# A change to a kernel

A Trainium2 kernel in raw Bass. Each change is traced through the code before it is run; then its result is given, and at the end why.

## The inputs

From the reference program:

~~~python
D_MODEL = 1024
BATCH = 1
SEQ = 512
DEPTH = 1
DEC_BATCH = 8
DEC_SEQ = 8
PAST_LEN = 2048
PAGE_SIZE = 128
SSM_WIDTH = D_MODEL // 2
SSM_GROUP = 16
SSM_GROUPS = SSM_WIDTH // SSM_GROUP
SSM_STATE = 64
DT_MIN = 0.001
DT_MAX = 0.1
SWA_HEADS = 8
SWA_KV_HEADS = 2
SWA_REP = SWA_HEADS // SWA_KV_HEADS
SWA_HEAD_DIM = 64
SWA_WIDTH = SWA_HEADS * SWA_HEAD_DIM
SWA_KV_WIDTH = SWA_KV_HEADS * SWA_HEAD_DIM
WINDOW = 128
REL_BUCKETS = 32
REL_MAX_DIST = 128
MEM_TOKENS = 256
MEM_HEADS = 4
MEM_HEAD_DIM = 128
MEM_WIDTH = MEM_HEADS * MEM_HEAD_DIM
N_BRANCHES = 3
IN_SPLITS = (SSM_WIDTH, SWA_WIDTH, SWA_KV_WIDTH, SWA_KV_WIDTH, MEM_WIDTH)
IN_COLS = sum(IN_SPLITS) + N_BRANCHES * D_MODEL
N_EXPERT_GROUPS = 4
EXPERTS_PER_GROUP = 8
N_EXPERTS = N_EXPERT_GROUPS * EXPERTS_PER_GROUP
TOP_K_IN_GROUP = 2
D_EXPERT = D_MODEL // 4
EPS = 1e-6
NEG_INF = -1e30
kernel_name = 'hybrid_s5_swa_sink_memx_hmoe_step'
~~~

The reference program's inputs, by name, type and shape:

~~~text
x_prompt: float32 [1, 512, 1024]
x_sample: float32 [8, 8, 1024]
cache_swa_k: float32 [1, 8, 128, 2, 64]
cache_swa_v: float32 [1, 8, 128, 2, 64]
state_ssm_re: float32 [1, 8, 32, 64]
state_ssm_im: float32 [1, 8, 32, 64]
cache_mem_k: float32 [1, 8, 256, 4, 128]
cache_mem_v: float32 [1, 8, 256, 4, 128]
mem_prompt: float32 [1, 256, 1024]
norm1_g: float32 [1, 1024]
w_in: float32 [1, 1024, 4864]
lam_re: float32 [1, 32, 64]
lam_im: float32 [1, 32, 64]
log_dt: float32 [1, 32]
bm_re: float32 [1, 32, 64, 16]
bm_im: float32 [1, 32, 64, 16]
cm_re: float32 [1, 32, 16, 64]
cm_im: float32 [1, 32, 16, 64]
d_skip: float32 [1, 512]
w_glu: float32 [1, 512, 512]
b_glu: float32 [1, 512]
sinks: float32 [1, 8]
rel_table: float32 [32, 8]
mem_norm_g: float32 [1, 1024]
w_mem_kv: float32 [1, 1024, 1024]
w_br_ssm: float32 [1, 512, 1024]
w_br_swa: float32 [1, 512, 1024]
w_br_mem: float32 [1, 512, 1024]
w_out: float32 [1, 1024, 1024]
norm2_g: float32 [1, 1024]
w_rg: float32 [1, 1024, 4]
b_rg: float32 [1, 4]
w_rexp: float32 [1, 1024, 32]
b_rexp: float32 [1, 32]
w_e_gate: float32 [1, 32, 1024, 256]
w_e_up: float32 [1, 32, 1024, 256]
w_e_down: float32 [1, 32, 256, 1024]
final_norm_g: float32 [1024]
~~~

## The kernel

This version passes the check below. Parts that the changes do not touch are left out, as marked.

~~~python
from contextlib import ExitStack
import concourse.bass as bass
from concourse import mybir
F32 = mybir.dt.float32
F32R = mybir.dt.float32r
U32 = mybir.dt.uint32
I32 = mybir.dt.int32
ALU = mybir.AluOpType
ACT = mybir.ActivationFunctionType
AX = mybir.AxisListType.X
P = 128
D = 1024
KT = D // P
NP_, NB, NQ = 512, 8, 8
T = NP_ + NB * NQ
TT = 5
ROWS = [128, 128, 128, 128, 64]
WROWS, WTOK = [64, 128, 128, 128, 128], [512, 0, 128, 256, 384]
# ... lines 19 to 26 left out
NE, DE = 32, 256
PAIRS = 2 * T
RB = 64
OVER = 20
BLK = NE + OVER
NPAIR, NPAIR_ALL = NE // 2, BLK // 2
NOROW = 4096
WB = 2048
NBLOCKS = 34
RING = 4
# ... lines 37 to 39 left out
O_W = 0
O_X = 8192
O_TH = 12800
O_Z = 17408
O_O = 19712
O_H = O_Z
# ... lines 46 to 49 left out
O_RS, O_EPS, O_KTS = 30784, 30800, 30816
O_ID = 31360
O_ONE = 31488
O_SM = 31616
O_PW = 32640
O_A = 34368
WORDS = 53136
REGIONS = [(0, O_TH), (O_TH, O_Z), (O_Z, O_A), (O_A, WORDS)]
S_LR, S_LI, S_LD, S_G1, S_GM, S_BG, S_DS, S_SK, S_SS = 0, 32, 64, 96, 104, 112, 116, 148, 156
N_SMALL = 158
S_T = 160
# ... lines 61 to 63 left out
A_VT, A_Y, A_UC, A_TAIL = O_A, O_A + 4096, O_A + 8704, O_A + 12800
# ... lines 65 to 68 left out
A_ZERO = A_TAIL + 5184
# ... lines 70 to 78 left out
A_WG = O_A
# ... lines 80 to 91 left out
M_G2, M_WR, M_BR, M_GT = O_TH, O_TH + 2048, O_TH + 2368, O_TH + 2408
M_R = O_TH + 2416
M_XG, M_XGT = 22528, 24576
M_THE, M_HID, M_HT, M_YO = 26624, 27136, 27648, 28160
M_IDX = 30208
M_JUNK = O_A + 14400
M_GF = M_XG
A_GL = A_TAIL
SLOTS_E = [O_A + 2048 * j for j in (5, 6)] + [O_W + 2048 * ((NBLOCKS - 1) % RING), O_SM]
SLOTS_E += [a for b in range(4) for a in (raw_at(NBLOCKS - 4 + b), HI_AT["w", b])]
SLOTS_E += [O_A + 14336, O_A + 16384, O_X, O_X + 2048, O_TH]
NSLOT = len(SLOTS_E)
assert max(SLOTS_E) + 2048 <= WORDS and O_X + 4096 <= O_TH
def plan_chunks():
# ... lines 106 to 113 stand in the diff
N_MAIN = 6 * NPAIR
N_CONST = 372
_at = [M_R]
# ... lines 117 to 119 left out
R_TRI, R_IOTA, R_GRP, R_PF = _take(128), _take(64), _take(32), _take(20)
R_LG, R_GM, R_IX = _take(40 * TT), _take(8 * TT), _take(8 * TT)
R_GX, R_GE, R_EP, R_EM, R_ED = _take(TT), _take(4 * TT), _take(32), _take(8 * TT), _take(TT)
# ... lines 123 to 135 stand in the diff
    jobs += [f"VT{i}" for i in range(4)] + [f"U{i}" for i in range(4)] + [f"B{i}" for i in range(4)]
    jobs += [f"g0{d}" for d in range(8)] + [f"qm{m}" for m in range(4)] + [f"Y{i}" for i in range(4)]
    jobs += [f"g{j}" for j in range(EARLY)]
# ... lines 139 to 142 left out
    for i in range(n + 1):
# ... lines 144 to 147 left out
        jobs += [f"T{i}"] if i < n else []
    jobs += pieces_at(n + 1)
    jobs += ["w00", "w20"]
# ... lines 151 to 157 stand in the diff
PIECES += [f"p{j}" for j in range(EARLY)]
for _j in range(EARLY, 16):
    PIECES += [f"p{_j}"] + (["p5"] if _j == 4 else []) + ([f"g{_j + 3}a", f"g{_j + 3}b"] if _j + 3 < 16 else [])
PIECES.pop(len(PIECES) - 1 - PIECES[::-1].index("p5"))
FILL = [1, 1, 1, 1, 1, 1, 1, 1, 1, 1, 2, 2, 4, 4, 4, 4]
def pieces_at(step):
    first = sum(FILL[:step])
# ... lines 165 to 183 left out
def build(nc, small, ssm, h0, xT, x, memT, mem, wstream, wexp, bias, sbias, skT, sv, mkT, mv, cache_k, cache_v,
# ... lines 185 to 189 left out
    y_d = nc.dram_tensor("expert_rows", [PAIRS, D], F32)
# ... lines 191 to 197 left out
    with ExitStack() as ctx:
        def sem(name):
            return ctx.enter_context(nc.semaphore(name))
        ps = [ctx.enter_context(nc.psum_tensor(f"ps{i}", [P, 1024], F32)) for i in range(4)]
        def view(tensors, off, dims, p0=0, pn=P):
            i = next(i for i, (_, end) in enumerate(REGIONS) if off < end) if isinstance(off, int) else 3
            start, end = REGIONS[i]
# ... lines 205 to 207 left out
        def at(off, *dims, p0=0, pn=P):
            return view(sb, off, dims, p0, pn)
        def r32(off, n):
            return view(sr, off, ((1, n),))
        def pat(i, off, *dims, p0=0, pn=P):
            return bass.AP(ps[i], p0 * 1024 + off, [[1024, pn]] + [[s, n] for s, n in dims])
        ident = at(O_ID, (1, 128))
        ps_ready = sem("ps_ready")
        ps_free = [sem(f"ps_free{i}") for i in range(4)]
        vec_step, act_step = sem("vec_step"), sem("act_step")
        w_ready = [sem(f"w_ready{i}") for i in range(RING)]
        w_used = sem("w_used")
        ld = {n: sem("ld_" + n) for n in ("small", "ssm", "const", "h0", "memT", "mem", "bias", "samp", "svn", "uc", "T",
                                          "rows", "wr", "gf")}
# ... lines 222 to 233 stand in the diff
        qm_sb, memn, memsq, mkv_sb, kmT_sb, thg_sb, zz_ready = (sem(n) for n in (
            "qm_sb", "memn", "memsq", "mkv_sb", "kmT_sb", "thg_sb", "zz_ready"))
        qz_ready, sel_ready = sem("qz_ready"), sem("sel_ready")
        stat_ready, exp_ready, p_ready, pt_ready, o_sb = (sem(n) for n in (
            "stat_ready", "exp_ready", "p_ready", "pt_ready", "o_sb"))
        ld_kv = [sem(f"ld_kv{i}") for i in range(4)]
        gate_sb, gate_used, h_ready = sem("gate_sb"), sem("gate_used"), sem("h_ready")
        ss2, rt_ready, x2_ready, x2T_sb, gate_d, gate_e, m_onehot, oh_ready, idx_ready = (
# ... lines 242 to 248 stand in the diff
        x2_out = [sem(f"x2_out{i}") for i in range(2)]
        ew_ready = [sem(f"ew_ready{i}") for i in range(NSLOT)]
        ew_used = sem("ew_used")
        xg_ready = [sem(f"xg_ready{i}") for i in range(2)]
        y_sent = [sem(f"y_sent{i}") for i in range(2)]
# ... lines 254 to 259 stand in the diff
            return J[job] % 4
        def filled(eng, job):
            eng.wait_ge(ps_ready, J[job] + 1)
        def free_count(job):
            return J[job] // 4 + 1
        def wait_pos(eng, sem_, count):
            if count > 0:
                eng.wait_ge(sem_, count)
        def gate_slot(j):
            return O_UG + j * T if j < EARLY else O_PW + (j % 3) * T
        def overflow(eng):
            eng.wait_ge(idx_ready, 2)
            return eng.value_load(at(M_IDX + 256 + OVER, (1, 1), pn=1).bitcast(I32), min_val=0, max_val=OVER)
        class Chain:
            def __init__(self, eng, step):
                self.eng, self.step, self.count, self.last = eng, step, {}, None
            def do(self, ins, to=None, value=None):
                to = self.step if to is None else to
                ins.then_inc(to, 1)
                self.count[id(to)] = self.count.get(id(to), 0) + 1
                self.last = (to, self.count[id(to)] if value is None else value)
            def free(self, ins, job):
                self.do(ins, ps_free[pair(job)], free_count(job))
            def settle(self):
                self.eng.wait_ge(*self.last)
        @block.sync
        def _(sp):
# ... lines 287 to 315 left out
            for n in range(3):
                if n == 2:
                    sp.wait_ge(w_used, NBLOCKS - 4)
                chunk(n, 2 * CHUNKS[n][1] + CHUNKS[n][3])
            sp.wait_ge(gate_used, 16)
            chunk(3, 2 * CHUNKS[3][1] + CHUNKS[3][3])
            for b in range(4):
                sp.wait_ge(w_used, NBLOCKS - 3 + b)
                for n in range(4 + 2 * b, 6 + 2 * b):
                    chunk(n, 2 * CHUNKS[n][1] + CHUNKS[n][3])
            sp.wait_ge(ss2, TT)
            for n in range(12, 14):
                chunk(n, 2 * CHUNKS[n][1] + CHUNKS[n][3])
# ... lines 329 to 354 stand in the diff
                sp.dma_start(out_y[WTOK[t]:WTOK[t] + R, :], at(O_H + t * D, (1, D), pn=R)).then_inc(y_st, 16)
            sp.wait_ge(y_st, 16 * TT)
        @block.tensor
        def _(pe):
            blocks_taken = [0]
            def take(job):
                if J[job] >= 4:
                    pe.wait_ge(ps_free[pair(job)], J[job] // 4)
# ... lines 363 to 372 left out
            def mm(*a, **kw):
                return signed(nc.tensor.matmul(*a, **kw))
# ... lines 375 to 378 left out
            def turn_tile(*a):
                return signed(nc.tensor.transpose(*a))
# ... lines 381 to 433 left out
            side_by_side("kv4", O_XG, [(w, 128), (w + 128, 128)]).then_inc(ps_ready, 1)
            owed.append((w_used, 1))
            pe.wait_ge(ld["const"], 16)
# ... lines 437 to 441 left out
            last.then_inc(ps_ready, 1)
            for m in range(4):
                if m % 2 == 0:
                    w = weights()
# ... lines 446 to 452 stand in the diff
                    g = 4 * i + n
# ... lines 454 to 460 stand in the diff
                    last = turn_tile(pat(pair(f"VT{i}"), n * 128, (1, 128)),
                                               at(O_O + (8 * i + n) * 128, (1, 128)), ident)
                last.then_inc(ps_ready, 1)
            for i in range(4):
# ... lines 465 to 470 left out
                last.then_inc(ps_ready, 1)
# ... lines 472 to 642 left out
            def piece(name):
# ... lines 644 to 650 left out
                if kind == "g":
                    half = "ab".index(name[-1])
# ... lines 653 to 745 left out
            for t in range(1, TT):
                for b in range(4):
                    job = f"w{b}{t}"
                    take(job)
                    if t == 1:
                        pe.wait_ge(lo_ready, LOWS.index(("w", b)) + 1)
# ... lines 752 to 754 left out
                    last.then_inc(ps_ready, 1)
# ... lines 756 to 760 left out
                            table(t - 2)
# ... lines 762 to 782 stand in the diff
                last.then_inc(xt_ps, 1)
            def gate_up(i, h):
                if h == 0:
                    pe.wait_ge(xT_sb, i + 1)
# ... lines 787 to 793 left out
                if h == 0:
                    last.then_inc(ew_used, 2)
                else:
                    last.then_inc(gu_ps, 1)
                    owed.append((ew_used, 2))
            def turn_hidden(i):
                pe.wait_ge(hid_ready, i + 1)
                wait_pos(pe, hT_sb, i)
                for c in range(2):
                    last = turn_tile(pat(2, c * 128, (1, 128)), at(M_HID + (i % 2) * 256 + c * 128, (1, 128)), ident)
                last.then_inc(hT_ps, 1)
            def down(i):
                pe.wait_ge(hT_sb, i + 1)
                wait_pos(pe, y_copied, i)
                w = [weights_of(("d", i, 0, x)) for x in range(2)]
                for half in range(2):
                    for c in range(2):
                        for x in range(2):
                            last = mm(pat(3, half * 512, (1, 512), p0=RB * x, pn=RB),
                                      at(M_HT + (i % 2) * 256 + c * 128 + RB * x, (1, RB)),
# ... lines 814 to 839 stand in the diff
                        R = WROWS[n % TT]
                        last = mm(pat(2, 512, (1, OVER // 2), p0=RB * x, pn=RB), at(R_TM + n * RB, (1, RB), pn=R),
# ... lines 842 to 847 stand in the diff
            fn = nc.scalar.activation
            for i in range(4):
                act.dma_start(at(O_XG + i * 2 * T, (1, 2 * T)), xT[:, i * 2 * T:(i + 1) * 2 * T]).then_inc(ld_xT[i], 16)
# ... lines 851 to 861 stand in the diff
                wait_pos(act, x_sq, t)
                fn(at(A_Y, (1, D)), at(A_XR[t], (1, D)), ACT.Square, accum_out=at(O_RS + t, (1, 1))).then_inc(x_sq, 1)
            act.wait_ge(x_sq, TT)
            fn(at(O_RS, (1, TT)), at(O_RS, (1, TT)), ACT.Sqrt, scale=1.0 / D, bias=at(O_EPS, (1, 1))).then_inc(root_ready, 1)
            def copy_out(job, dst, src, to, **kw):
# ... lines 867 to 869 left out
                act.sem_inc(to, 1)
# ... lines 871 to 1020 left out
            def gate_half(name):
                j, half = int(name[1:-1]), "ab".index(name[-1])
# ... lines 1023 to 1105 left out
            for t in range(TT):
# ... lines 1107 to 1115 left out
                ss = at(R_SS + t, (1, 1), pn=R)
# ... lines 1117 to 1125 left out
            fn(at(R_ED, (1, 5)), at(R_ED, (1, 5)), ACT.Exp).then_inc(gate_e, 1)
            def rows_turned(i):
                act.wait_ge(xt_ps, i + 1)
                wait_pos(act, gu_ps, i - 1)
                fn(at(M_XGT + (i % 2) * 1024, (1, 1024)), pat(0, 0, (1, 1024)), ACT.Copy).then_inc(xT_sb, 1)
            def hidden_turned(i):
                act.wait_ge(hT_ps, i + 1)
                wait_pos(act, y_ps, i - 1)
                fn(at(M_HT + (i % 2) * 256, (1, 256)), pat(2, 0, (1, 256)), ACT.Copy).then_inc(hT_sb, 1)
            def gate(i):
                act.wait_ge(gu_ps, i + 1)
# ... lines 1137 to 1150 stand in the diff
                pairs(NPAIR, NPAIR_ALL)
            fn(at(R_SS + 15, (1, 1)), at(O_EPS, (1, 1)), ACT.Sqrt)
            for t in range(TT):
# ... lines 1154 to 1160 stand in the diff
        def _(dve):
            c = Chain(dve, vec_step)
            v = nc.vector
            def sm(k, n=32, p0=0, pn=P):
                return at(O_SM + S_T + 32 * k, (1, n), p0=p0, pn=pn)
            def op(ins, settle=True):
# ... lines 1167 to 1177 stand in the diff
                    dve.wait_ge(ld_xT[kt // 2], 16)
# ... lines 1179 to 1185 stand in the diff
            op(v.tensor_scalar(sm(8), sm(8), MAGIC, None, ALU.subtract))
            for part in (TWO_PI_A, TWO_PI_B, TWO_PI_C):
# ... lines 1188 to 1194 left out
            dve.wait_ge(ld["const"], 16)
            for t in range(TT):
                R = ROWS[t]
                op(v.tensor_scalar(at(O_DG + t * 128, (1, R), pn=R), at(O_ID, (1, R), pn=R), at(O_RS + t, (1, 1), pn=R), None,
# ... lines 1199 to 1206 stand in the diff
            op(v.memset(pw(pr, 0), 1.0), False)
            op(v.memset(pw(pi, 0), 0.0), False)
# ... lines 1209 to 1242 left out
            for kt in range(KT):
                ins = v.tensor_tensor(at(O_X + kt * T, (1, T)), at(O_XG + kt * T, (1, T)), pat(pair("rsb"), 0, (1, T)), ALU.mult)
# ... lines 1245 to 1257 left out
            tmp = O_Z
# ... lines 1259 to 1266 left out
            for hf in range(2):
# ... lines 1268 to 1271 left out
                                   ALU.mult), False)
                op(v.tensor_tensor(at(tmp, *dims), at(c2 + g0 * CH, (CH, 16), (0, 9), (1, CH)),
# ... lines 1274 to 1280 stand in the diff
            filled(dve, "kv4")
            for hf in range(2):
# ... lines 1283 to 1285 left out
                                   at(Q1 + 7 * 32 + g0, (1, 16), (-32, L), (0, CH)), ALU.mult), False)
                op(v.tensor_tensor(at(tmp, *dims), at(bi_ + g0 * CH, (CH, 16), (0, L), (1, CH)),
# ... lines 1288 to 1294 stand in the diff
            dve.wait_ge(ld["const"], 16)
            op(v.tensor_tensor(at(tmp, (CH, G), (1, CH), pn=CH), at(O_ID, (0, G), (1, CH), pn=CH),
                               at(O_SM + S_DS, (1, G), (0, CH), pn=CH), ALU.mult))
# ... lines 1298 to 1391 left out
            ins = v.scalar_tensor_tensor(at(O_Z, (1, 4 * T)), at(A_THG, (1, 4 * T)), 1.0, at(O_Z, (1, 4 * T)), ALU.add, ALU.mult)
# ... lines 1393 to 1396 left out
            def maxima(n):
# ... lines 1398 to 1402 left out
                if kind in ("w", "ws"):
# ... lines 1404 to 1411 left out
                    else:
# ... lines 1413 to 1415 left out
                        for kv in range(2):
                            ins = v.scalar_tensor_tensor(at(sc + kv * 512, (256, 2), (1, keys)),
# ... lines 1418 to 1551 left out
            n5 = TT
# ... lines 1553 to 1572 left out
            def inverse_norm(t):
                ss = at(R_SS + t, (1, 1), pn=WROWS[t])
# ... lines 1575 to 1590 left out
            def choose(t):
                R, lg, gm, ix = WROWS[t], R_LG + 40 * t, R_GM + 8 * t, R_IX + 8 * t
                em, gx, mk = R_EM + 8 * t, R_GX + t, R_MK + 32 * t
# ... lines 1594 to 1615 left out
                if t:
                    ins = v.tensor_tensor(mc, at(R_MC + 32 * (t - 1), (1, 32)), at(R_M + 32 * t, (1, 32)), ALU.add)
# ... lines 1618 to 1620 left out
            def place_rows(t):
                R, mk = WROWS[t], R_MK + 32 * t
                filled(dve, f"rk{t}")
                c.free(v.tensor_tensor(at(R_TM, (32, 2), (1, 32), pn=R), at(mk, (32 * n5, 2), (1, 32), pn=R),
                                       pat(pair(f"rk{t}"), 0, (0, 2), (1, 32), pn=R), ALU.mult), f"rk{t}")
                c.settle()
# ... lines 1627 to 1632 stand in the diff
                if t == 0:
                    c.free(v.tensor_scalar(tb, part, -1.0, float(NOROW), ALU.mult, ALU.add), f"tb{t}")
# ... lines 1635 to 1653 left out
            for t in range(1, TT):
# ... lines 1655 to 1658 left out
                choose(t - 1)
# ... lines 1660 to 1673 stand in the diff
            cnt, nb, inc, ovo = R_CNT, R_NB, R_NB + 32, R_NB + 64
            filled(dve, "cnt")
            c.free(v.tensor_copy(at(cnt, (1, 32)), pat(pair("cnt"), 0, (1, 32))), "cnt")
# ... lines 1677 to 1697 left out
            def hidden(i):
# ... lines 1699 to 1703 left out
                wait_pos(dve, hT_ps, i - 1)
# ... lines 1705 to 1717 stand in the diff
            with dve.If(overflow(dve) > 0):
                ra, ob, fl, ov = (at(o, (1, 10)) for o in (R_RA, R_OB, R_FL, R_OV))
                op(v.tensor_tensor(at(R_TM, (32, 10), (1, 32)), at(R_MK, (32, 10), (1, 32)), at(ovo, (0, 10), (1, 32)), ALU.mult))
# ... lines 1721 to 1729 left out
                c.do(v.tensor_tensor(at(R_TM, (RB, 10), (1, RB)), at(R_IOTA, (0, 10), (1, RB)), at(R_RA, (1, 10), (0, RB)),
                                     ALU.is_equal), oh2_ready)
# ... lines 1732 to 1746 stand in the diff
                ss = at(R_SS + 8 + t, (1, 1), pn=R)
                dve.wait_ge(rootf, t + 1)
                if t == 0:
                    dve.wait_ge(ld["gf"], 16)
# ... lines 1751 to 1758 left out
        def _(pool):
            stores = [0]
# ... lines 1761 to 1767 stand in the diff
                R = ROWS[t]
# ... lines 1769 to 1771 left out
            pool.dma_start(at(A_UC, (1, 4096), pn=NC), u_d[:, :].rearrange("(c j) f -> c (j f)", j=L)).then_inc(ld["uc"], 16)
# ... lines 1773 to 1821 left out
            pool.dma_start(at(M_G2, (1, D)), bass.AP(rows.tensor, rows.offset, [[0, P], [1, D]])).then_inc(ld["rows"], 16)
            pool.dma_start(at(M_WR, (1, 368)), wr).then_inc(ld["wr"], 16)
            pool.dma_start(at(R_TRI, (1, N_CONST - 128)), const[:, 128:N_CONST]).then_inc(ld["rows"], 16)
# ... lines 1825 to 1833 stand in the diff
                    nc.gpsimd.tensor_tensor(at(M_X2, (1, D), pn=R), at(O_H + t * D, (1, D), pn=R), at(M_G2, (1, D), pn=R),
# ... lines 1835 to 1840 stand in the diff
            pool.wait_ge(xg_clear, 1)
            def gather(i):
                wait_pos(pool, xt_ps, i - 1)
                pool.indirect_dma_start(
# ... lines 1845 to 1871 stand in the diff
    return w.reshape(-1, P, w.shape[1]).transpose(1, 0, 2).reshape(P, -1)
def kernel(**inputs):
# ... lines 1874 to 1896 left out
    at = np.cumsum([0, 512, 512, 256, 512])
# ... lines 1898 to 1916 left out
    gu = cat([a["w_e_gate"][0], a["w_e_up"][0]], axis=2).reshape(NE, KT, P, 2 * DE).transpose(0, 2, 1, 3).reshape(NE, P, -1)
# ... lines 1918 to 1937 left out
    rows = cat([a["norm2_g"][0], a["final_norm_g"]])[None]
# ... lines 1939 to 1941 left out
    ins = dict(small=small, ssm=ssm, h0=h0, xT=xT, x=x, memT=memT, mem=a["mem_prompt"][0], wstream=wstream, wexp=wexp, bias=bias, sbias=sbias,
               skT=skT, sv=sv, mkT=mkT, mv=mv, cache_k=ck, cache_v=cv, const=const.astype(f32), rows=rows, wr=wr)
# ... lines 1944 to 1962 left out
~~~

## The check

Each version is built for the chip and then run in the instruction-level simulator with its race detector on. The run must end, and the outputs must be finite and agree with the reference within bounds. A version can fail by a data race, a semaphore race, a deadlock, NaN or inf, wrong values, a read of memory that it has not written, or a refusal by the build. The simulator fills memory that was never written with NaN and refuses most reads of bytes that still belong to an earlier tile.

## Change 1, to the kernel above

~~~diff
--- before.py
+++ after.py
@@ -106,8 +106,9 @@
     chunks = []
     for first, end in ((0, NPAIR), (NPAIR, NPAIR_ALL)):
         for i in range(first, end + 1):
-            chunks += [("gu", i, h, x) for h in range(2) for x in range(2)] if i < end else []
-            chunks += [("d", i - 1, 0, x) for x in range(2)] if i > first else []
+            halves = [[("gu", i, h, x) for x in range(2)] for h in range(2)] if i < end else [[], []]
+            before = [("d", i - 1, 0, x) for x in range(2)] if i > first else []
+            chunks += halves[0] + before + halves[1] if i == end - 1 else halves[0] + halves[1] + before
     return chunks
 CHUNKS = plan_chunks()
 CHUNK_AT = {name: n for n, name in enumerate(CHUNKS)}
@@ -123,13 +124,21 @@
 R_EK, R_MK, R_M, R_MC = _take(2 * TT), _take(64 * TT), _take(32 * TT), _take(32 * TT)
 R_TM = O_PW + 1024
 R_SIDE = R_TM + 192
+R_SEL = [O_X + 4096 + 128 * t for t in range(4)] + [R_SIDE]
 assert R_SIDE + 512 <= O_A
 R_NB, R_RA, R_OB, R_FL, R_OV = _take(96), _take(10), _take(10), _take(10), _take(10)
 R_W0, R_W1, R_SS = _take(TT), _take(TT), _take(16)
 R_RH, R_EV, R_TB = _take(256), _take(256), _take(64)
 R_BV, R_CNT = R_LG, R_TM
+HELD = NPAIR - 1
+R_HW = R_GE
+HELD_PS = [768, 256, 384, 512, 640]
+DIAG_AT = [R_RH + 128 * j for j in range(4)] + [O_KTS + 128 * j for j in range(4)] + [M_WR + 128 * j for j in range(2)]
+FIRST_Y = CHUNK_AT["gu", HELD - 1, 0, 1] - 4
+Y_AT = [SLOTS_E[(FIRST_Y + t) % NSLOT] for t in range(TT)]
+M_TJ = SLOTS_E[(FIRST_Y + TT + 1) % NSLOT]
 assert 10 * OVER <= 40 * TT
-assert _at[0] <= O_Z
+assert _at[0] <= O_Z and O_KTS + 512 <= O_ID and M_WR + 256 <= M_BR
 def plan_jobs():
     jobs = [f"u{t}" for t in range(TT)] + ["rsb"] + [f"kv{t}" for t in range(TT)] + ["kT"]
     jobs += [f"q{m}" for m in range(4)] + [f"K{i}" for i in range(8)]
@@ -151,7 +160,7 @@
     for t in range(1, TT):
         jobs += [f"w0{t}", f"x2T{t - 1}"] + ([f"tb{t - 2}"] if t >= 2 else [])
         jobs += [f"w1{t}", f"lg{t - 1}", f"w2{t}", f"w3{t}", f"rk{t - 1}"]
-    jobs += ["x2T4", "tb3", "lg4", "rk4", "tb4", "cnt"]
+    jobs += ["x2T4", "tb3", "lg4", "rk4", "tb4", "cnt", "xs"]
     return {j: i for i, j in enumerate(jobs)}
 EARLY = 4
 PIECES = [f"c{d}" for d in range(8)] + [f"g{j}{h}" for j in range(EARLY, EARLY + 3) for h in "ab"]
@@ -222,12 +231,11 @@
         ld_x4 = sem("ld_x4")
         ld_xT = [sem(f"ld_xT{i}") for i in range(4)]
         ld_row = [sem(f"ld_row{t}") for t in range(TT)]
-        x_sq, ones_set, gx_ready, xn_ready = sem("x_sq"), sem("ones_set"), sem("gx_ready"), sem("xn_ready")
+        x_sq, consts_set, gx_ready, xn_ready = sem("x_sq"), sem("consts_set"), sem("gx_ready"), sem("xn_ready")
         rs_ready, diag_ready = sem("rs_ready"), sem("diag_ready")
         u_sb, kv_sb, kT_sb, kts_sb, q_sb = (sem(n) for n in ("u_sb", "kv_sb", "kT_sb", "kts_sb", "q_sb"))
         u_out, kvs_out, kz_out = sem("u_out"), sem("kvs_out"), sem("kz_out")
-        exp_ssm, trig, ang_ready, par_ready = sem("exp_ssm"), sem("trig"), sem("ang_ready"), sem("par_ready")
-        zero_set, y_built, vt_built = sem("zero_set"), sem("y_built"), sem("vt_built")
+        ssm_act, ang_ready, par_ready, ssm_built = sem("ssm_act"), sem("ang_ready"), sem("par_ready"), sem("ssm_built")
         ks_sb, vt_sb, ug_sb = sem("ks_sb"), sem("vt_sb"), sem("ug_sb")
         scan, scanned = sem("scan"), sem("scanned")
         yc_sb, gelu_in, gelu_th, zc_ready, z_sb = sem("yc_sb"), sem("gelu_in"), sem("gelu_th"), sem("zc_ready"), sem("z_sb")
@@ -242,7 +250,7 @@
             sem(n) for n in ("ss2", "rt_ready", "x2_ready", "x2T_sb", "gate_d", "gate_e", "m_onehot", "oh_ready", "idx_ready"))
         oh2_ready, tb2_ps, over_step, side_ready, wr_ready, rs_last, x2_gain = (
             sem(n) for n in ("oh2_ready", "tb2_ps", "over_step", "side_ready", "wr_ready", "rs_last", "x2_gain"))
-        hi_ready, lo_ready = sem("hi_ready"), sem("lo_ready")
+        hi_ready, lo_ready, pick_ready = sem("hi_ready"), sem("lo_ready"), sem("pick_ready")
         xg_clear = sem("xg_clear")
         t_ready, svn_ready, up_sb, root_ready = sem("t_ready"), sem("svn_ready"), sem("up_sb"), sem("root_ready")
         k_out = [sem(f"k_out{i}") for i in range(4)]
@@ -254,6 +262,7 @@
         xt_ps, xT_sb, gu_ps, th_ready, hid_ready, hT_ps, hT_sb, y_ps, y_copied = (
             sem(n) for n in ("xt_ps", "xT_sb", "gu_ps", "th_ready", "hid_ready", "hT_ps", "hT_sb", "y_ps", "y_copied"))
         ssf, rootf, y_sum, y_done, y_st = (sem(n) for n in ("ssf", "rootf", "y_sum", "y_done", "y_st"))
+        held_ps, held_sb, more_ps = sem("held_ps"), sem("held_sb"), sem("more_ps")
         out_st = sem("out_st")
         block = ctx.enter_context(nc.Block())
         def pair(job):
@@ -329,26 +338,36 @@
             filled(sp, f"lg{TT - 1}")
             sp.wait_ge(x2_out[0], 48)
             sp.wait_ge(x2_out[1], 32)
-            sp.wait_ge(xg_ready[0], 16)
             for n in range(14, N_MAIN):
                 wait_pos(sp, ew_used, n + 1 - NSLOT)
                 chunk(n, 2 * CHUNKS[n][1] + CHUNKS[n][3])
+            def load_results():
+                for t in range(TT):
+                    R = WROWS[t]
+                    for k in range(2):
+                        sp.dma_start(at(Y_AT[t] + k * D, (1, D), pn=R),
+                                     y_d[k * T + WTOK[t]:k * T + WTOK[t] + R, :]).then_inc(ld_row[t], 16)
+            def load_gain():
+                sp.dma_start(at(M_GF, (1, D)), bass.AP(rows.tensor, rows.offset + D, [[0, P], [1, D]])).then_inc(ld["gf"], 16)
+            sp.wait_ge(xt_ps, NPAIR)
+            load_gain()
+            sp.wait_ge(ew_used, FIRST_Y + TT)
+            for s in range(2):
+                sp.wait_ge(y_sent[s], 16 * (NPAIR // 2))
+            load_results()
             with sp.If(overflow(sp) > 0):
+                for t in range(TT):
+                    sp.wait_ge(ld_row[t], 48 if t < TT - 1 else 64)
                 for n in range(N_MAIN, len(CHUNKS)):
                     j = 2 * (CHUNKS[n][1] - NPAIR) + CHUNKS[n][3]
                     e = sp.value_load(at(M_IDX + 256 + j, (1, 1), pn=1).bitcast(I32), min_val=0, max_val=NE - 1)
                     sp.wait_ge(ew_used, n + 1 - NSLOT)
                     chunk(n, e)
+                sp.wait_ge(xt_ps, NPAIR_ALL)
+                load_gain()
                 for s in range(2):
-                    sp.wait_ge(y_sent[s], 16 * (NPAIR_ALL // 2))
-            for s in range(2):
-                sp.wait_ge(y_sent[s], 16 * (NPAIR // 2))
-            sp.dma_start(at(M_GF, (1, D)), bass.AP(rows.tensor, rows.offset + D, [[0, P], [1, D]])).then_inc(ld["gf"], 16)
-            for t in range(TT):
-                R = WROWS[t]
-                for k in range(2):
-                    sp.dma_start(at(A_WG + t * 2048 + k * D, (1, D), pn=R),
-                                 y_d[k * T + WTOK[t]:k * T + WTOK[t] + R, :]).then_inc(ld_row[t], 16)
+                    sp.wait_ge(y_sent[s], 16 * (NPAIR_ALL // 2 + s))
+                load_results()
             for t in range(TT):
                 R = WROWS[t]
                 sp.wait_ge(y_done, t + 1)
@@ -446,7 +465,7 @@
                 columns(f"q{m}", w + (m % 2) * 128, 256, O_X, KT).then_inc(ps_ready, 1)
                 if m % 2:
                     owed.append((w_used, 1))
-            pe.wait_ge(y_built, 1)
+            pe.wait_ge(ssm_built, 1)
             for i in range(8):
                 take(f"K{i}")
                 for n in range(4):
@@ -454,7 +473,7 @@
                     last = mm(pat(pair(f"K{i}"), n * 128, (1, 128), pn=CH), at(O_TH + 2048 + g * CH, (1, CH)),
                               at(A_Y + g * 144, (1, 128)), start=True, stop=True)
                 last.then_inc(ps_ready, 1)
-            pe.wait_ge(vt_built, 1)
+            pe.wait_ge(ssm_built, 2)
             for i in range(4):
                 take(f"VT{i}")
                 for n in range(8):
@@ -762,21 +781,37 @@
                     if b == 1:
                         logits(t - 1)
                 ranks(t - 1)
+            def first_rows(t):
+                R = WROWS[t]
+                pe.wait_ge(pick_ready, t + 1)
+                if t == 0:
+                    take("xs")
+                for kt in range(KT):
+                    last = mm(pat(pair("xs"), kt * 128, (1, 128)), at(O_H + t * D + kt * 128, (1, 128), pn=R),
+                              at(R_SEL[t], (1, 128), pn=R), start=(t == 0 and kt % 4 == 0),
+                              stop=(t == TT - 1 and kt % 4 == 3))
+                if t == TT - 1:
+                    last.then_inc(ps_ready, 1)
             turn_norm(4)
             table(3)
             logits(4)
+            first_rows(0)
+            first_rows(1)
             ranks(4)
+            first_rows(2)
             table(4)
             pe.wait_ge(m_onehot, TT + 1)
             take("cnt")
             mm(pat(pair("cnt"), 0, (1, 32)), at(O_ONE, (1, 128)), at(R_MC + (TT - 1) * 32, (1, 32)),
                start=True, stop=True).then_inc(ps_ready, 1)
+            first_rows(3)
+            first_rows(4)
             def weights_of(name):
                 n = CHUNK_AT[name]
                 pe.wait_ge(ew_ready[n % NSLOT], 16 * (n // NSLOT + 1))
                 return SLOTS_E[n % NSLOT]
             def turn_rows(i):
-                pe.wait_ge(xg_ready[i % 2], 16 * (i // 2 + 1))
+                pe.wait_ge(xg_ready[i % 2], 16 * ((i + 1) // 2))
                 wait_pos(pe, xT_sb, i)
                 for kt in range(KT):
                     last = turn_tile(pat(0, kt * 128, (1, 128)), at(M_XG + (i % 2) * 1024 + kt * 128, (1, 128)), ident)
@@ -814,26 +849,38 @@
                                       at(w[x] + c * 1024 + half * 512, (1, 512)), start=(c == 0), stop=(c == 1))
                 last.then_inc(y_ps, 1)
                 owed.append((ew_used, 2))
+            def turn_held():
+                pe.wait_ge(pick_ready, 2 * TT)
+                for t in range(TT):
+                    R = WROWS[t]
+                    last = turn_tile(pat(2, HELD_PS[t], (1, R)), at(R_SEL[t], (1, 128), pn=R), at(O_ID, (1, R), pn=R))
+                last.then_inc(held_ps, 1)
             def body(i, first, last):
                 gate_up(i, 0)
                 if not first:
                     turn_hidden(i - 1)
+                if last:
+                    down(i - 1)
                 gate_up(i, 1)
                 if not last:
                     turn_rows(i + 1)
-                if not first:
+                if i == HELD - 1:
+                    turn_held()
+                if not first and not last:
                     down(i - 1)
             for i in range(4):
                 last_job = max(j for j in J.values() if j % 4 == i)
                 pe.wait_ge(ps_free[i], last_job // 4 + 1)
             def pairs(i0, i1):
-                turn_rows(i0)
+                if i0:
+                    turn_rows(i0)
                 for i in range(i0, i1):
                     body(i, first=(i == i0), last=(i == i1 - 1))
                 turn_hidden(i1 - 1)
                 down(i1 - 1)
             pairs(0, NPAIR)
-            with pe.If(overflow(pe) > 0):
+            flag = overflow(pe)
+            with pe.If(flag > 0):
                 pe.wait_ge(oh2_ready, 1)
                 for x in range(2):
                     for n in range(10):
@@ -842,6 +889,25 @@
                                   at(R_BV + n * OVER + x, (2, OVER // 2), pn=R), start=(n == 0), stop=(n == 9))
                 last.then_inc(tb2_ps, 1)
                 pairs(NPAIR, NPAIR_ALL)
+                pe.wait_ge(y_copied, NPAIR_ALL)
+                for t in range(TT):
+                    pe.wait_ge(ld_row[t], 80 if t < TT - 1 else 96)
+            pe.wait_ge(held_sb, 1)
+            for t in range(TT):
+                R = WROWS[t]
+                if t == TT - 1:
+                    pe.wait_ge(y_sum, t - 3)
+                pe.wait_ge(ld_row[t], 48 if t < TT - 1 else 64)
+                for k in range(2):
+                    for half in range(2):
+                        mm(pat(t % 4, half * 512, (1, 512), pn=R), at(DIAG_AT[2 * t + k], (1, R), pn=R),
+                           at(Y_AT[t] + k * D + half * 512, (1, 512), pn=R), start=(k == 0), stop=False)
+                if t == 0:
+                    pe.wait_ge(y_copied, NPAIR)
+                for half in range(2):
+                    last = mm(pat(t % 4, half * 512, (1, 512), pn=R), at(R_SEL[t], (1, R)),
+                              at(M_YO + HELD % 2 * 1024 + half * 512, (1, 512)), start=False, stop=True)
+                last.then_inc(more_ps, 1)
         @block.scalar
         def _(act):
             c = Chain(act, act_step)
@@ -851,11 +917,11 @@
             act.dma_start(at(O_TH, (1, 2048)), ssm).then_inc(ld["ssm"], 16)
             act.dma_start(at(O_ID, (1, 128)), const[:, 0:128]).then_inc(ld["const"], 16)
             act.wait_ge(ld["small"], 16)
-            fn(at(O_SM + S_T, (1, 32)), at(O_SM + S_LD, (1, 32)), ACT.Exp).then_inc(exp_ssm, 1)
+            fn(at(O_SM + S_T, (1, 32)), at(O_SM + S_LD, (1, 32)), ACT.Exp).then_inc(ssm_act, 1)
             act.wait_ge(ang_ready, 1)
-            fn(at(O_SM + S_T + 32, (1, 32)), at(O_SM + S_T + 64, (1, 32)), ACT.Exp).then_inc(exp_ssm, 1)
-            fn(at(O_SM + S_T + 96, (1, 64)), at(O_SM + S_T + 160, (1, 64)), ACT.Sin).then_inc(trig, 1)
-            act.wait_ge(ones_set, 2)
+            fn(at(O_SM + S_T + 32, (1, 32)), at(O_SM + S_T + 64, (1, 32)), ACT.Exp).then_inc(ssm_act, 1)
+            fn(at(O_SM + S_T + 96, (1, 64)), at(O_SM + S_T + 160, (1, 64)), ACT.Sin).then_inc(ssm_act, 1)
+            act.wait_ge(consts_set, 2)
             for t in range(TT):
                 R = ROWS[t]
                 act.wait_ge(ld_row[t], 16 if t < TT - 1 else 32)
@@ -1137,14 +1203,22 @@
                 wait_pos(act, hid_ready, i - 1)
                 fn(at(M_THE + (i % 2) * 256, (1, 256)), pat(1, (i % 2) * 512, (1, 256)), ACT.Tanh, scale=0.5)\
                     .then_inc(th_ready, 1)
+            def held_turned():
+                act.wait_ge(held_ps, 1)
+                fn(at(R_SEL[1], (1, 384)), pat(2, HELD_PS[1], (1, 384)), ACT.Copy)
+                fn(at(R_SEL[4], (1, 128)), pat(2, HELD_PS[4], (1, 128)), ACT.Copy)
+                c.do(fn(at(R_SEL[0], (1, 64)), pat(2, HELD_PS[0], (1, 64)), ACT.Copy), held_sb)
             def pairs(i0, i1):
-                rows_turned(i0)
+                if i0:
+                    rows_turned(i0)
                 for i in range(i0, i1):
                     if i > i0:
                         hidden_turned(i - 1)
                     gate(i)
                     if i < i1 - 1:
                         rows_turned(i + 1)
+                    if i == HELD - 1:
+                        held_turned()
                 hidden_turned(i1 - 1)
             pairs(0, NPAIR)
             with act.If(overflow(act) > 0):
@@ -1154,7 +1228,7 @@
                 R = WROWS[t]
                 ss = at(R_SS + 8 + t, (1, 1), pn=R)
                 act.wait_ge(y_sum, t + 1)
-                fn(at(M_JUNK, (1, D), pn=R), at(O_H + t * D, (1, D), pn=R), ACT.Square, accum_out=ss).then_inc(ssf, 1)
+                fn(at(M_TJ, (1, D), pn=R), at(O_H + t * D, (1, D), pn=R), ACT.Square, accum_out=ss).then_inc(ssf, 1)
                 act.wait_ge(ssf, t + 1)
                 fn(ss, ss, ACT.Sqrt, scale=1.0 / D, bias=at(O_EPS, (1, 1), pn=R)).then_inc(rootf, 1)
         @block.vector
@@ -1167,11 +1241,11 @@
                 c.do(ins)
                 if settle:
                     c.settle()
-            v.memset(at(O_RS, (1, 16)), 1.0).then_inc(ones_set, 1)
-            dve.wait_ge(ones_set, 1)
+            v.memset(at(O_RS, (1, 16)), 1.0).then_inc(consts_set, 1)
+            dve.wait_ge(consts_set, 1)
             op(v.memset(at(O_EPS, (1, 1)), EPS))
-            v.memset(at(O_ONE, (1, 128)), 1.0).then_inc(ones_set, 1)
-            v.memset(at(A_ZERO, (1, 112)), 0.0).then_inc(zero_set, 1)
+            v.memset(at(O_ONE, (1, 128)), 1.0).then_inc(consts_set, 1)
+            v.memset(at(A_ZERO, (1, 112)), 0.0).then_inc(consts_set, 1)
             dve.wait_ge(ld["small"], 16)
             for kt in range(KT):
                 if kt % 2 == 0:
@@ -1179,7 +1253,7 @@
                 c.do(v.tensor_scalar(at(O_XG + kt * T, (1, T)), at(O_XG + kt * T, (1, T)), at(O_SM + S_G1 + kt, (1, 1)), None,
                                      ALU.mult), gx_ready)
             op(v.tensor_scalar(at(O_SM + S_BG, (1, 4)), at(O_SM + S_BG, (1, 4)), 0.5, None, ALU.mult))
-            dve.wait_ge(exp_ssm, 1)
+            dve.wait_ge(ssm_act, 1)
             op(v.tensor_tensor(sm(2), at(O_SM + S_LR, (1, 32)), sm(0), ALU.mult), False)
             op(v.tensor_tensor(sm(7), at(O_SM + S_LI, (1, 32)), sm(0), ALU.mult))
             op(v.tensor_scalar(sm(8), sm(7), 1.0 / 6.283185307179586, MAGIC, ALU.mult, ALU.add))
@@ -1199,8 +1273,7 @@
                                    ALU.mult), False)
             c.settle()
             dve.sem_inc(diag_ready, 1)
-            dve.wait_ge(exp_ssm, 2)
-            dve.wait_ge(trig, 1)
+            dve.wait_ge(ssm_act, 3)
             pr, pi = O_PW, O_PW + 288
             def pw(base, j, n=1, **kw):
                 return at(base + j * 32, (1, 32 * n), **kw)
@@ -1274,7 +1347,7 @@
                                    at(P2 + g0, (1, 16), (32, 9), (0, CH)), ALU.mult))
                 ins = v.tensor_tensor(at(A_Y + g0 * 144, (1, 2304)), at(A_Y + g0 * 144, (1, 2304)), at(tmp, (1, 2304)), ALU.add)
                 if hf:
-                    c.do(ins, y_built)
+                    c.do(ins, ssm_built)
                 else:
                     c.do(ins)
                 c.settle()
@@ -1288,7 +1361,7 @@
                                    at(Q2 + 7 * 32 + g0, (1, 16), (-32, L), (0, CH)), ALU.mult))
                 ins = v.tensor_tensor(at(O_O + g0 * 128, (1, 2048)), at(O_O + g0 * 128, (1, 2048)), at(tmp, (1, 2048)), ALU.add)
                 if hf:
-                    c.do(ins, vt_built)
+                    c.do(ins, ssm_built)
                 else:
                     c.do(ins)
                 c.settle()
@@ -1627,6 +1700,22 @@
                 op(v.tensor_reduce(at(R_RA + t, (n5, 2), pn=R), at(R_TM, (32, 2), (1, 32), pn=R), AX, ALU.add))
                 c.do(v.tensor_tensor(at(R_RH + (t % 2) * 128, (RB, 2), (1, RB), pn=R), at(R_IOTA, (0, 2), (1, RB), pn=R),
                                      at(R_RA + t, (n5, 2), (0, RB), pn=R), ALU.is_equal), oh_ready)
+            def select_first(t):
+                R, mk, sel, tmp = WROWS[t], R_MK + 32 * t, R_SEL[t], R_SIDE + 128
+                c.settle()
+                for k in range(2):
+                    op(v.scalar_tensor_tensor(at((sel, tmp)[k], (RB, 2), (1, RB), pn=R),
+                                              at(R_RH + (t % 2) * 128 + k * RB, (0, 2), (1, RB), pn=R), at(R_SS + t, (1, 1), pn=R),
+                                              at(mk + 32 * n5 * k, (1, 2), (0, RB), pn=R), ALU.mult, ALU.mult), k)
+                c.do(v.tensor_tensor(at(sel, (1, 128), pn=R), at(sel, (1, 128), pn=R), at(tmp, (1, 128), pn=R), ALU.add),
+                     pick_ready)
+            def first_turned():
+                filled(dve, "xs")
+                c.free(v.tensor_tensor(at(M_XGT, (128, KT), (1, 128)), pat(pair("xs"), 0, (128, KT), (1, 128)),
+                                       at(M_GT, (1, KT), (0, 128)), ALU.mult), "xs")
+                c.settle()
+                dve.sem_inc(xt_ps, 1)
+                dve.sem_inc(xT_sb, 1)
             def add_table(t):
                 filled(dve, f"tb{t}")
                 tb, part = at(R_TB, (1, 32)), pat(pair(f"tb{t}"), 0, (1, 32))
@@ -1660,14 +1749,17 @@
                 add_h(2, t)
                 add_h(3, t)
                 place_rows(t - 1)
+                select_first(t - 1)
                 if t < TT - 1:
                     norm(t)
             add_table(3)
             inverse_norm(4)
             choose(4)
             place_rows(4)
+            select_first(4)
             add_table(4)
             dve.sem_inc(idx_ready, 1)
+            first_turned()
             op(v.tensor_tensor(at(R_GE, (4, n5), (1, 4)), at(R_LG, (40, n5), (1, 4)), at(R_GM, (8, n5), (0, 4)), ALU.subtract), False)
             c.do(v.tensor_tensor(at(R_ED, (1, n5)), at(R_EM + 1, (8, n5)), at(R_EM, (8, n5)), ALU.subtract), gate_d)
             c.settle()
@@ -1705,13 +1797,33 @@
                 v.tensor_tensor(hid, th, u, ALU.mult).then_inc(hid_ready, 1)
             def result(i):
                 dve.wait_ge(y_ps, i + 1)
-                wait_pos(dve, y_sent[i % 2], 16 * (i // 2))
+                wait_pos(dve, y_sent[i % 2], 16 * (i // 2 + i % 2))
                 v.tensor_copy(at(M_YO + (i % 2) * 1024, (1, 1024)), pat(3, 0, (1, 1024))).then_inc(y_copied, 1)
+            def hold(t):
+                R, tmp = WROWS[t], R_SIDE + 128
+                if t == 0:
+                    for k in range(2):
+                        op(v.tensor_tensor(at(R_HW + 2 * n5 * k, (2, n5), (1, 2)), at(R_MK + 32 * n5 * k + 2 * HELD, (32, n5), (1, 2)),
+                                           at((R_W0, R_W1)[k], (1, n5), (0, 2)), ALU.mult), k)
+                for k in range(2):
+                    op(v.tensor_scalar(at(DIAG_AT[2 * t + k], (1, R), pn=R), at(O_ID, (1, R), pn=R),
+                                       at((R_W0, R_W1)[k] + t, (1, 1), pn=R), None, ALU.mult), False)
+                    op(v.tensor_tensor(at((R_SEL[t], tmp)[k], (RB, 2), (1, RB), pn=R), at(R_IOTA, (0, 2), (1, RB), pn=R),
+                                       at(R_RA + n5 * k + t, (0, 2), (0, RB), pn=R), ALU.is_equal))
+                    op(v.tensor_tensor(at((R_SEL[t], tmp)[k], (RB, 2), (1, RB), pn=R), at((R_SEL[t], tmp)[k], (RB, 2), (1, RB), pn=R),
+                                       at(R_HW + 2 * n5 * k + 2 * t, (1, 2), (0, RB), pn=R), ALU.mult))
+                c.do(v.tensor_tensor(at(R_SEL[t], (1, 128), pn=R), at(R_SEL[t], (1, 128), pn=R), at(tmp, (1, 128), pn=R), ALU.add),
+                     pick_ready)
+                c.settle()
             def pairs(i0, i1):
                 for i in range(i0, i1):
+                    if i == i1 - 1:
+                        result(i - 1)
                     hidden(i)
-                    if i > i0:
+                    if i0 < i < i1 - 1:
                         result(i - 1)
+                    if HELD - 6 <= i < HELD - 1:
+                        hold(i - HELD + 6)
                 result(i1 - 1)
             pairs(0, NPAIR)
             main, c = c, Chain(dve, over_step)
@@ -1732,15 +1844,17 @@
                 dve.wait_ge(tb2_ps, 1)
                 op(v.tensor_copy(at(R_TB, (1, OVER // 2)), pat(2, 512, (1, OVER // 2))))
                 numbers(R_TB, NPAIR, OVER // 2)
+                dve.wait_ge(held_sb, 1)
+                for t in range(TT):
+                    op(v.memset(at(R_SEL[t], (1, 128)), 0.0))
                 pairs(NPAIR, NPAIR_ALL)
+                dve.wait_ge(ld["gf"], 32)
             c = main
             def combine(t):
                 R = WROWS[t]
                 h = at(O_H + t * D, (1, D), pn=R)
-                dve.wait_ge(ld_row[t], 48 if t < TT - 1 else 64)
-                op(v.scalar_tensor_tensor(h, at(A_WG + t * 2048, (1, D), pn=R), at(R_W0 + t, (1, 1), pn=R), h, ALU.mult, ALU.add))
-                c.do(v.scalar_tensor_tensor(h, at(A_WG + t * 2048 + D, (1, D), pn=R), at(R_W1 + t, (1, 1), pn=R), h,
-                                            ALU.mult, ALU.add), y_sum)
+                dve.wait_ge(more_ps, t + 1)
+                c.do(v.tensor_tensor(h, h, pat(t % 4, 0, (1, D), pn=R), ALU.add), y_sum)
             def finish(t):
                 R = WROWS[t]
                 h = at(O_H + t * D, (1, D), pn=R)
@@ -1761,7 +1875,7 @@
             def store(dst, src):
                 pool.dma_start(dst, src).then_inc(out_st, 16)
                 stores[0] += 1
-            pool.wait_ge(zero_set, 1)
+            pool.wait_ge(consts_set, 3)
             pool.dma_start(k_d[:, :, 0:112].rearrange("(a g) h c -> (g h) a c", g=8),
                            at(A_ZERO, (0, 4), (1, 112))).then_inc(kz_out, 16)
             for t in range(TT):
@@ -1825,9 +1939,6 @@
             for t in range(TT):
                 R = WROWS[t]
                 if t == TT - 1:
-                    filled(pool, f"w3{t}")
-                    nc.gpsimd.memset(at(M_XG, (1, 2048)), 0.0).then_inc(xg_clear, 1)
-                if t == TT - 1:
                     pool.wait_ge(h_ready, 4 * TT)
                     pool.wait_ge(ld["rows"], 32)
                     pool.wait_ge(x2_out[0], 32)
@@ -1835,6 +1946,9 @@
                                             ALU.mult).then_inc(x2_gain, 1)
                 pool.wait_ge(x2_ready, t + 1)
                 pool.dma_start(x2_d[WTOK[t]:WTOK[t] + R, :], at(M_X2 + (t % 2) * 1024, (1, D), pn=R)).then_inc(x2_out[t % 2], 16)
+            filled(pool, f"w3{TT - 1}")
+            nc.gpsimd.memset(at(M_XG, (1, 2048)), 0.0).then_inc(xg_clear, 1)
+            nc.gpsimd.memset(at(M_YO + HELD % 2 * 1024, (1, 1024)), 0.0).then_inc(xg_clear, 1)
             pool.wait_ge(idx_ready, 1)
             pool.wait_ge(x2_out[0], 48)
             pool.wait_ge(x2_out[1], 32)
@@ -1845,27 +1959,36 @@
                     out=at(M_XG + (i % 2) * 1024, (1, D)), out_offset=None, in_=x2_d[:, :],
                     in_offset=bass.IndirectOffsetOnAxis(at(M_IDX + 128 + i, (1, 1)).bitcast(U32), 0),
                     bounds_check=T - 1, oob_is_err=False).then_inc(xg_ready[i % 2], 16)
-            def scatter(i):
-                pool.wait_ge(y_copied, i + 1)
+            def scatter(i, zeros=False):
+                if zeros:
+                    pool.wait_ge(xg_clear, 2)
+                else:
+                    pool.wait_ge(y_copied, i + 1)
                 pool.indirect_dma_start(
                     out=y_d[:, :], out_offset=bass.IndirectOffsetOnAxis(at(M_IDX + i, (1, 1)).bitcast(U32), 0),
                     in_=at(M_YO + (i % 2) * 1024, (1, D)), in_offset=None,
                     bounds_check=PAIRS - 1, oob_is_err=False).then_inc(y_sent[i % 2], 16)
             def pairs(i0, i1):
-                gather(i0)
+                if i0:
+                    gather(i0)
                 gather(i0 + 1)
                 for i in range(i0, i1):
                     if i + 2 < i1:
                         gather(i + 2)
+                    if i == 0:
+                        scatter(HELD, zeros=True)
                     if i > i0:
                         scatter(i - 1)
-                scatter(i1 - 1)
-                for s in range(2):
-                    pool.wait_ge(y_sent[s], 16 * (i1 // 2))
             pairs(0, NPAIR)
+            for s in range(2):
+                pool.wait_ge(y_sent[s], 16 * (NPAIR // 2))
             with pool.If(overflow(pool) > 0):
                 pool.wait_ge(idx_ready, 3)
+                scatter(HELD)
                 pairs(NPAIR, NPAIR_ALL)
+                scatter(NPAIR_ALL - 1)
+                for s in range(2):
+                    pool.wait_ge(y_sent[s], 16 * (NPAIR_ALL // 2 + s))
             pool.wait_ge(out_st, 16 * stores[0])
 def columns_block(w, cols):
     w = w[:, cols]
~~~

### Trace

1. Hunks in order.
- `plan_chunks`: for the last pair, the `d` chunks move between the two `gu` halves.
- New names `R_SEL`, `HELD`=15, `R_HW`, `HELD_PS`, `DIAG_AT`, `FIRST_Y`, `Y_AT`, `M_TJ`; new job `xs`.
- Semaphores merged into `consts_set`, `ssm_act`, `ssm_built`; new `pick_ready`, `held_ps`, `held_sb`, `more_ps`.
- SP: the `xg_ready[0]` wait goes; gain and results load into `M_GF` and `Y_AT` before the `If`.
- PE: `first_rows` into `ps[pair("xs")]`; new `xg_ready` count; `turn_held` into `ps[2]`; reordered last body; final combining matmuls into `ps[t % 4]`.
- ACT: renames, `held_turned`, no `rows_turned(0)`, junk to `M_TJ`.
- DVE: renames, `select_first`, `first_turned`, new `y_sent` count, `hold`, overflow memsets, `combine` from PSUM.
- Pool: moved memset, a second memset of `M_YO+1024`, zero scatter, no `gather(0)`, no main `scatter(15)`.

2. Can a merged semaphore be met by the wrong increment? `ssm_act`: the second increment follows `act.wait_ge(ang_ready, 1)`, which DVE gives only after its own wait for 1; the wait for 3 needs all three. `ssm_built`: `c.settle()` separates its two increments. `consts_set`: DVE waits for 1 before issuing the others, and Pool's wait for 3 needs all. ACT's wait for 2 counts the `O_RS` and `O_ONE` memsets; the `O_RS` memset is inside the count.

3. Job `xs`. It is four places after `lg4` and shares its pair; `take("xs")` waits for DVE to free `lg4`, which PE has just filled. `ps_ready` increments run lg4, rk4, tb4, cnt, xs, as in `J`. `first_rows(4)` needs `pick_ready` 5, given by `select_first(4)` ahead of `first_turned`. The increments of `m_onehot` are left out. `start` is set at t=0 for kt=0 and kt=4, the first matmul of each bank. The Trainium skill, "PSUM — Partial Sum Buffer", states that such a first matmul clears the bits of the whole bank, so later groups on disjoint columns overwrite and then accumulate. kt=1..3 and 5..7 fit that idiom.

4. `first_turned` writes `M_XGT` (24576..25600) after `filled(dve, "xs")`, then raises `xt_ps` and `xT_sb` to 1, replacing pair 0's PE and ACT increments. It no longer stands behind the `x2_out` waits. The address of `M_X2` and the other users of `R_SIDE` are left out.

5. `xg_ready`. Parity 0 now counts gathers 2, 4, …; `turn_rows(2)` waits 16·(3//2)=16, `turn_rows(14)` waits 112 for seven gathers. Parity 1: `turn_rows(1)` waits 16, `turn_rows(15)` 128 for eight. With overflow, gather 16 is the eighth even one and 17//2=8. The counts agree.

6. `y_sent`. Parity 1 receives the zero scatter, then scatters 1, 3, …, 13: eight, 128. Parity 0 receives 0..14: 128. `result(1)` waits 16, so the zero scatter has read `M_YO+1024` before it is overwritten; `result(15)` waits 128. With overflow, `scatter(HELD)` is the ninth, `result(17)` waits 144, and the end count is 9+5=14=13+1. The zero scatter writes pair 15's rows of `y_d`, so `load_results` reads written rows.

7. Slots. `NSLOT`=2+2+8+5=17. Pair 0 has 4 chunks and pairs 1..13 six each, so `("gu",14,0,1)` is 83 and `FIRST_Y`=79. `Y_AT` takes slots 11..15, last used by chunks 79..83; chunk 95 lands in slot 10. `sp.wait_ge(ew_used, FIRST_Y + TT)` is 84, covering chunks 0..83. `M_TJ` is slot 85%17=0, whose chunk is consumed in body 14. `load_gain` overwrites `M_XG` after `xt_ps` 16, when `turn_rows(14)` has read it. `ld_row` goes from 16 (32) to 48 (64), as PE waits.

8. Can the last body deadlock? PE: `gate_up(15,0)`, `turn_hidden(14)`, `down(14)` needing `hT_sb` 15 and `y_copied` 14. ACT's `hidden_turned(14)` needs `hT_ps` 15 and `y_ps` 13; DVE's `result(13)` runs in trip 14, and `result(14)` precedes `hidden(15)`. The chunk order h0, d14, h1 matches PE's. No cycle forms. `pick_ready` reaches 10 at `hold(4)`, DVE trip 13.

9. `turn_held` and bank 0 of `ps[2]`. A bank holds 512 fp32 columns. `turn_hidden` writes columns 0..255 and `hidden_turned` reads them on ACT. `HELD_PS[1]`=256 and `HELD_PS[2]`=384 fall in the same bank, on all 128 partitions. In body 14 PE issues `turn_hidden(13)`, `gate_up(14,1)`, `turn_rows(15)`, `turn_held`. Is ACT's `hidden_turned(13)`, which raises `hT_sb` to 14, ordered before `turn_held`?
- `pe.wait_ge(pick_ready, 2 * TT)` traces back through `result(12)` and `down(12)` to `hT_sb` 13 only.
- `turn_rows(15)` waits `xT_sb` 15, from `rows_turned(14)`, which ACT issues before `hidden_turned(13)`.
- `xg_ready[1]` 128 traces back to `xt_ps` 14.
- `hT_sb` 14 is first awaited in `down(13)`, after `turn_held`.

The middle of `gate_up` is left out. No printed line orders the PE write against the ACT read.

10. The reverse direction. `held_turned` reads `pat(2, HELD_PS[1], (1, 384))`, columns 256..639, directly after `rows_turned(15)`. That instruction raises `xT_sb` to 16 and releases `gate_up(15,0)`; next PE runs `turn_hidden(14)`, writing columns 0..255 with waits `hid_ready` 15 (from DVE's `hidden(14)`, behind `gate(14)`, earlier on ACT) and `hT_sb` 14. `held_sb` is new, so every use of it is printed, and PE awaits it only after `pairs` and the `If`. The unchanged lines of `gate_up` cannot wait on a later ACT signal, since the next one, `hT_sb` 15, itself depends on `turn_hidden(14)`. The Trainium skill, "PSUM — Partial Sum Buffer", states that two engines on one bank and quadrant collide even at disjoint columns. The PE write and the ACT read of bank 0 are unordered.

11. Final matmuls. `ps[0]` was last read by `rows_turned(15)`, behind `xT_sb` 16; `ps[1]` by `hidden(15)`, behind `hid_ready` 16; `ps[2]` by `hidden_turned(15)`, behind `hT_sb` 16; `ps[3]` is first written at t=3, after `y_copied` 16; t=4 waits `y_sum` 1. Each bank's group begins with `start` at k=0. `R_SEL[0]` is rewritten for 64 columns on 128 partitions, matching `at(R_SEL[t], (1, R))`. `combine` has one PSUM input. The first two copies of `held_turned` carry no increment and rely on the third's `held_sb`, a smaller risk.

12. `hold` rewrites `R_SEL` after `filled(dve, "xs")`, so `first_rows` has read it. `R_HW` needs 20 words and `R_GE` has 20. `DIAG_AT` reuses `R_RH`, `R_EV`, `O_KTS` and `M_WR` from trip 9; `R_EV`'s readers are left out. `R_SEL[0..3]` spans 12288..12800, between slots 15 and 16, touching neither.

13. Weighing. Counts, slots and accumulation flags close, and no cycle appears. The unordered pairs of steps 9 and 10 lie on the main path, in bodies 14 and 15, whatever the overflow flag; step 10 is closed by no line. The addresses are disjoint, so a report depends on bank-level detection and possibly on overlap in time. The forecast is a data race, a PSUM bank conflict on bank 0 of `ps[2]`.

Verdict before the run: it fails with a data race (chance of passing: 27 in 100).

### Result

The version failed with a data race.

~~~text
PsumBankConflict: PSUM bank conflict (core 0): PE WRITE(ps2) and the earlier Activation READ(ps2) both use PSUM bank 4, partitions 0-31, and nothing orders them: the earlier instruction is Activation instruction #298 and engine PE is only synchronized with Activation instructions through #297.
Prior Instruction I-6471 : ACT Activation wait:S[y_ps]>=12 out=[dt.float32@sb2_set+10496:[[16960, 128], [1, 256]]] in=[dt.float32@ps2_set:[[1024, 128], [1, 256]], 0, 1, 0] func=ActivationFunctionType.Copy  update:S[hT_sb]++1
Current Instruction I-5034 :  PE Matmult out=[dt.float32@ps2_set+256:[[1024, 128], [1, 128]]] in=[dt.float32@sb2_set+13952:[[16960, 128], [1, 128]], dt.float32@sb0_set+12416:[[12800, 128], [1, 128]]] start_tensor_calc=True stop_tensor_calc=True is_transpose=True tile_size=(128, 128) tile_position=(0, 0) 
~~~

## Trying a fix

Steps 9 and 10 found this. `ps2_set+256` from `sb0_set+12416` is `turn_held`'s t=1 transpose of `R_SEL[1]`; the Activation with `S[y_ps]>=12` and output `sb2_set+10496` is `hidden_turned(13)`. Bank 4 needs `hT_sb` 14 before `turn_held`, and `held_sb` 1 before `turn_hidden(14)`.

~~~diff
--- before.py
+++ after.py
@@ -834,4 +834,6 @@
             def turn_hidden(i):
                 pe.wait_ge(hid_ready, i + 1)
+                if i == HELD - 1:
+                    pe.wait_ge(held_sb, 1)
                 wait_pos(pe, hT_sb, i)
                 for c in range(2):
@@ -852,4 +854,5 @@
             def turn_held():
                 pe.wait_ge(pick_ready, 2 * TT)
+                pe.wait_ge(hT_sb, HELD - 1)
                 for t in range(TT):
                     R = WROWS[t]
~~~

`hT_sb` 14 comes from `hidden_turned(13)`, which needs only `hT_ps` 14 and `y_ps` 12, both already issued by PE. `held_sb` 1 needs `held_ps` 1, raised in body 14 before `turn_hidden(14)`. Neither wait closes a cycle, and both orders across bank 0 of `ps[2]` are then fixed. No count or address moves. The remaining risk is a second fault behind the first, in the rewritten combining or in left-out users of reused words. Chance of passing: 80 in 100.

The patched version passed the check.

The run confirms that the two waits clear the reported conflict; no chip ran it. The `held_sb` wait was not run alone, so its need rests on step 10. "Needs only" omits ACT's queue order: `rows_turned(14)` also precedes that copy. The patch cures the fault, giving up PE's overlap with both ACT reads. Still to mend in the overflow branch: Pool's `scatter(HELD)` needs an `ld_row` wait, and `gather(16)` must be ordered after the first `load_gain`.

## Why change 1 failed

The rule that decides is in the Trainium skill, "PSUM — Partial Sum Buffer": two engines on one bank and quadrant collide even at disjoint columns. Before the change, `turn_hidden` was the expert loop's only printed PE writer of this bank, and its `wait_pos(pe, hT_sb, i)` put each write after ACT's previous copy.

A chip would be harmed if the two accesses overlap in time: the page gives a collision error and mostly wrong data for the reader.

The trace in hindsight. The forecast was right: step 9 decided it.

Step 6's counts hold: for parity 1, `scatter(HELD)` is the ninth, and 17, 19, 21, 23 and 25 are the five after it, so 9+5=14=13+1. It did not look at the overflow branch's other hazard: `scatter(HELD)` rewrites pair 15's rows of `y_d`, and no printed line orders that write after the first `load_results` reads them. PE waits for the second load in that branch, so the first load's values go unused, but the accesses stay unordered. Its statement that `load_results` reads written rows is false for the first load in that branch, since the rows of the overflow pairs are written only by scatters 16 to 25. Step 7 also missed that the first `load_gain` and `gather(16)` both write `M_XG`: the gather waits for `xt_ps` 15 and no printed line makes it wait for `ld["gf"]`, so the gain could land on the gathered rows. The patched version leaves this as it was, and its pass does not show it safe.

Step 9 rested partly on the left-out middle of `gate_up`; the message shows no ordering there. Step 13's doubt about detection is settled in part: the check reports by bank, and its stated ground is a missing order.

To carry over. When a change places new PE outputs in free columns of a PSUM tensor that a loop already uses, map the columns to 512-word banks. Then find an order, direct or through other waits, in both directions between each new access and the other engines' accesses to that bank in the same 32-partition quadrant. Accesses in different quadrants of one bank do not collide.
